# A change to a kernel

A Trainium2 kernel in raw Bass. Each change is traced through the code before it is run; then its result is given, and at the end why.

## The inputs

From the reference program:

~~~python
D_MODEL = 1024
BATCH = 1
SEQ = 1024
DEPTH = 1
DEC_BATCH = 8
DEC_SEQ = 4
PAST_LEN = 1024
PAGE_SIZE = 128
ATT_HEADS = 8
ATT_HEAD_DIM = 64
ATT_QK_W = ATT_HEADS * 2 * ATT_HEAD_DIM
ATT_V_W = ATT_HEADS * 2 * ATT_HEAD_DIM
Q_BLOCK = 128
S5_CH = 16
S5_WIDTH = D_MODEL
S5_GROUPS = S5_WIDTH // S5_CH
S5_STATE = 64
IN_COLS = 2 * ATT_QK_W + ATT_V_W + S5_WIDTH + 2 * D_MODEL
IN_SPLITS = (ATT_QK_W,
             2 * ATT_QK_W,
             2 * ATT_QK_W + ATT_V_W,
             2 * ATT_QK_W + ATT_V_W + S5_WIDTH,
             2 * ATT_QK_W + ATT_V_W + S5_WIDTH + D_MODEL)
PEER_HEADS = 8
PEER_KEY_DIM = 256
PEER_N_KEYS = 128
PEER_N_EXPERTS = PEER_N_KEYS * PEER_N_KEYS
PEER_TOPK = 16
PEER_BLOCK = 128
RMS_EPS = 1e-6
kernel_name = "hybrid_diffattn_s5_peer_step"
~~~

The reference program's inputs, by name, type and shape:

~~~text
x_prompt: float32 [1, 1024, 1024]
x_sample: float32 [8, 4, 1024]
cache_k: float32 [1, 80, 128, 8, 128]
cache_v: float32 [1, 80, 128, 8, 128]
state_s5_re: float32 [1, 8, 64, 64]
state_s5_im: float32 [1, 8, 64, 64]
page_table: int32 [8, 8]
norm_mix_g: float32 [1, 1024]
w_in: float32 [1, 1024, 6144]
lambda_q1: float32 [1, 64]
lambda_k1: float32 [1, 64]
lambda_q2: float32 [1, 64]
lambda_k2: float32 [1, 64]
subln_g: float32 [1, 128]
s5_a_re: float32 [1, 64, 64]
s5_a_im: float32 [1, 64, 64]
s5_log_step: float32 [1, 64]
s5_b_re: float32 [1, 64, 64, 16]
s5_b_im: float32 [1, 64, 64, 16]
s5_c_re: float32 [1, 64, 16, 64]
s5_c_im: float32 [1, 64, 16, 64]
s5_d: float32 [1, 64, 16]
w_glu: float32 [1, 1024, 1024]
b_glu: float32 [1, 1024]
w_proj_att: float32 [1, 1024, 1024]
w_proj_s5: float32 [1, 1024, 1024]
w_out: float32 [1, 1024, 1024]
norm_ffn_g: float32 [1, 1024]
peer_w_query: float32 [1, 1024, 2048]
peer_sub_keys: float32 [1, 8, 2, 128, 128]
peer_u: float32 [1, 16384, 1024]
peer_v: float32 [1, 16384, 1024]
norm_final_g: float32 [1024]
~~~

## The kernel

This version passes the check below. Parts that the changes do not touch are left out, as marked.

~~~python
from contextlib import ExitStack
import math
import numpy as np
import concourse.bass as bass
from concourse import mybir
F32 = mybir.dt.float32
U32 = mybir.dt.uint32
I32 = mybir.dt.int32
ALU = mybir.AluOpType
ACT = mybir.ActivationFunctionType
AX = mybir.AxisListType
P = 128
D = 1024
KC = D // P
SEQ = 1024
NSEQ, NNEW = 8, 4
NS = NSEQ * NNEW
T = SEQ + NS
TT = SEQ // P
NC3 = 3
CW = T // NC3
H = 8
HD = 64
# ... lines 24 to 28 left out
PH, PK, TOPK = 8, 128, 16
# ... lines 30 to 39 left out
START = 1
# ... lines 41 to 43 left out
def hybrid_step(nc, dr, out):
    root = ExitStack()
    with root:
        started = {n: root.enter_context(nc.semaphore(n)) for n in START_AT_ONE}
        def sem(name):
            return started[name] if name in started else root.enter_context(nc.semaphore(name))
# ... lines 50 to 54 left out
        ps = root.enter_context(nc.psum_tensor("ps", [P, 8, 512], F32))
        ident = sbuf(root, "ident", [P, P])
# ... lines 57 to 59 left out
        neg_lam = sbuf(root, "neg_lam", [P, 2])
        arena = sbuf(root, "arena", [P, ARENA])
        def lay(at, shape, dt=F32):
            n = int(np.prod(shape))
            assert at + n <= ARENA, (at, shape)
            flat = arena[:, at:at + n]
            if dt != F32:
                flat = flat.bitcast(dt)
            names = [f"d{i}" for i in range(len(shape))]
            if len(shape) == 1:
                return flat
            return flat.rearrange(f"p ({' '.join(names)}) -> p {' '.join(names)}",
                                  **{m: s for m, s in zip(names[1:], shape[1:])})
        w_in = [sem(f"w_in{k}") for k in range(2)]
        acc_ready = [sem(f"acc_ready{k}") for k in range(2)]
        acc_free = [sem(f"acc_free{k}") for k in range(2)]
        pairs = 0
# ... lines 77 to 86 left out
        def stat_products(pe, i, k, wbuf, moving, pairs):
            pe.wait_ge(w_in[k], i * 16 + 16 * (pairs + 1))
            for c in range(NC3):
                pe.wait_ge(acc_free[k], i * 3 + (3 * pairs + c + 1))
                for kc in range(KC):
                    last = nc.tensor.matmul(ps[:, 3 * k + c, 0:CW], wbuf[:, k, kc * P:(kc + 1) * P],
                                            moving[:, kc, c * CW:(c + 1) * CW],
                                            start=(kc == 0), stop=(kc == KC - 1))
                last.then_inc(acc_ready[k], 1)
# ... lines 96 to 98 left out
        hT = lay(AT_HT, [KC, T])
        if True:
# ... lines 101 to 122 left out
            with nc.Block() as block:
# ... lines 124 to 169 left out
                def _(dve):
# ... lines 171 to 193 left out
                    nc.vector.tensor_scalar(neg_lam[:, 1:2], neg_lam[:, 0:1], -LAM_INIT, None, ALU.add).then_inc(lam_v, 1)
# ... lines 195 to 235 left out
        with nc.Block() as block:
            @block.sync
            def _(sp):
# ... lines 239 to 245 left out
                sp.dma_start(scr_h, hT.rearrange("p c t -> p (c t)")).then_inc(spill, 16)
                sp.wait_ge(spill, 16)
            @block.tensor
            def _(pe):
                n = 0
                for k in range(2):
                    pe.wait_ge(slab_in[k], 16)
                    for s in range(ST8 + NNEW):
# ... lines 254 to 256 left out
                        for kc in range(KC):
                            tok = hT[:, kc, s:SEQ:ST8] if s < ST8 else hT[:, kc, SEQ + s - ST8:T:NNEW]
# ... lines 259 to 276 left out
            def _(act):
                dt_, mag, ang, r2 = sm[:, 3, :], sm[:, 4, :], sm[:, 5, :], sm[:, 6:8, :]
                act.wait_ge(par_in, 112)
                nc.scalar.activation(dt_, sm[:, 2, :], ACT.Exp).then_inc(par_a, 1)
                act.wait_ge(par_v, 1)
                nc.scalar.activation(mag, mag, ACT.Exp).then_inc(par_a, 1)
# ... lines 283 to 285 left out
                for k in range(2):
                    for s in range(ST8 + NNEW):
# ... lines 288 to 291 left out
                        nc.scalar.activation(dst, ps[0:rows, n % 4, :].rearrange("p (g c) -> p g c", c=CH), ACT.Copy).then_inc(u_free, 1)
                        n += 1
                for q in range(G // 4):
                    act.wait_ge(ug_ready, q + 1)
                    nc.scalar.activation(ug[:, 4 * q:4 * q + 4, :].rearrange("p g t -> p (g t)"), ps[:, 4 + q % 3, :],
                                         ACT.Copy).then_inc(ug_free, 1)
                act.wait_ge(ug_ready, G // 4 + 1)
                nc.scalar.activation(ua[0:64].rearrange("p g q -> p (g q)"), ps[0:64, 7, :], ACT.Copy).then_inc(ug_free, 1)
# ... lines 300 to 352 left out
        with nc.Block() as block:
# ... lines 354 to 373 left out
            def _(act):
                for q in range(G // 8):
                    for par_ in range(2):
                        act.wait_ge(k_ready, 2 * q + 2)
                        nc.scalar.activation(kst[0:CH, 8 * q + par_:8 * q + 8:2].rearrange("p g t c -> p g (t c)"),
                                             ps[0:CH, 2 * (q % 2) + par_, :].rearrange("p (g m) -> p g m", g=4),
                                             ACT.Copy).then_inc(k_free, 1)
            @block.vector
            def _(dve):
                dd = lay(AT_HH, [G, CH])[0:CH]
                nc.vector.tensor_tensor(dd, ident[0:CH, 0:CH].unsqueeze(1).broadcast_to([CH, G, CH]),
                                        d_s5[0:CH].unsqueeze(2).broadcast_to([CH, G, CH]), ALU.mult).then_inc(k_d, 1)
                dve.wait_ge(k_d, 1)
                dve.wait_ge(k_free, G // 4)
                nc.vector.tensor_tensor(kst[0:CH, :, 0, :], kst[0:CH, :, 0, :], dd, ALU.add).then_inc(k_d, 1)
# ... lines 389 to 400 left out
        with nc.Block() as block:
            @block.vector
            def _(dve):
# ... lines 404 to 412 left out
                nc.vector.memset(neg_lam[:, 0:1], 1.0).then_inc(w_v, 1)
        NW = 6 * ST8
        with nc.Block() as block:
# ... lines 416 to 443 left out
            def _(act):
                for gp in range(GP):
# ... lines 446 to 449 left out
                    nc.scalar.activation(st4[0:64, gp % 2].rearrange("p r m -> p (r m)"), ps[0:64, gp % 2, 256:512],
                                         ACT.Copy).then_inc(wT_free, 1)
# ... lines 452 to 463 left out
        with nc.Block() as block:
            @block.vector
            def _(dve):
                l_re = pw[:, 8, 0, :].unsqueeze(1).broadcast_to([P, 2, GP])
                l_im = pw[:, 8, 1, :]
                with dve.Fori(0, NCH) as n:
# ... lines 470 to 477 left out
                    nc.vector.tensor_tensor(nxt, nxt, ta, ALU.add).then_inc(rec, 1)
                    dve.wait_ge(rec, n * 4 + 2)
                    nc.vector.tensor_tensor(nxt[:, 0, :], nxt[:, 0, :], tb[:, 0, :], ALU.subtract).then_inc(rec, 1)
                    nc.vector.tensor_tensor(nxt[:, 1, :], nxt[:, 1, :], tb[:, 1, :], ALU.add).then_inc(rec, 1)
# ... lines 482 to 547 left out
        AT_ZT, AT_S5O, AT_MT, AT_WB = 0, AT_TOE, AT_TOE + KC * T, AT_WK
        zT = lay(AT_ZT, [KC, T])
        z_ready, z_free = sem("z_ready"), sem("z_free")
        with nc.Block() as block:
# ... lines 552 to 567 left out
            def _(dve):
# ... lines 569 to 573 left out
                dve.wait_ge(z_ready, 2 * KC + 1)
# ... lines 575 to 578 left out
        wbuf = lay(AT_WB, [2, D])
        gate = lay(AT_WB + 2 * D, [2, NC3, CW])
        mul_t = lay(AT_WB + 2 * D + 2 * NC3 * CW, [CW])
        s5oT = lay(AT_S5O, [KC, T])
        mT = lay(AT_MT, [KC, T])
        gl_ready, gl_used, hT_back = sem("gl_ready"), sem("gl_used"), sem("hT_back")
        chunk = lambda c: slice(c * CW, (c + 1) * CW)
        def one(a):
            return a.rearrange("p a n -> p (a n)")
        NGLU = KC // 2
        with nc.Block() as block:
            @block.sync
            def _(sp):
                sp.dma_start(hT.rearrange("p c t -> p (c t)"), scr_h).then_inc(hT_back, 16)
                stat_loads(sp, wbuf, T_GLU, NGLU, pairs)
                sp.wait_ge(hT_back, 16)
            @block.tensor
            def _(pe):
                with pe.Fori(0, NGLU) as i:
                    for k in range(2):
                        stat_products(pe, i, k, wbuf, zT, pairs)
            @block.scalar
            def _(act):
                with act.Fori(0, NGLU) as i:
                    for k in range(2):
                        for c in range(NC3):
                            act.wait_ge(acc_ready[k], i * 3 + (3 * pairs + c + 1))
                            act.wait_ge(gl_used, START + i * 6)
                            alone(act)
                            nc.scalar.activation(gate[:, k, c, :], ps[:, 3 * k + c, 0:CW], ACT.Sigmoid,
                                                 bias=b_glu[:, bass.ds(i * 2 + k, 1)]).then_inc(acc_free[k], 1)
            @block.vector
            def _(dve):
                with dve.Fori(0, NGLU) as i:
                    for k in range(2):
                        for c in range(NC3):
                            dve.wait_ge(acc_free[k], i * 3 + (3 * pairs + c + 4))
                            m = bass.ds(i * 2 + k, 1)
                            nc.vector.tensor_tensor(one(s5oT[:, m, chunk(c)]), one(zT[:, m, chunk(c)]), gate[:, k, c, :],
# ... lines 618 to 620 left out
        def merge(block, tile0, other, fold, pairs):
            @block.sync
            def _(sp):
                stat_loads(sp, wbuf, tile0, KC, pairs)
            @block.tensor
            def _(pe):
                with pe.Fori(0, KC) as i:
                    stat_products(pe, i, 0, wbuf, hT, pairs)
                    stat_products(pe, i, 1, wbuf, other, pairs)
            @block.scalar
            def _(act):
                with act.Fori(0, KC) as i:
                    for c in range(NC3):
                        act.wait_ge(acc_ready[0], i * 3 + (3 * pairs + c + 1))
                        act.wait_ge(acc_free[1], i * 3 + (3 * pairs + 3))
                        nc.scalar.activation(gate[:, 0, c, :], ps[:, c, 0:CW], ACT.Sigmoid).then_inc(acc_free[0], 1)
            @block.vector
            def _(dve):
                with dve.Fori(0, KC) as i:
                    for c in range(NC3):
                        dve.wait_ge(acc_free[0], i * 3 + (3 * pairs + c + 4))
                        dve.wait_ge(acc_ready[1], i * 3 + (3 * pairs + c + 1))
                        dst = one(mT[:, bass.ds(i, 1), chunk(c)])
                        if not fold:
                            nc.vector.tensor_tensor(dst, ps[:, 3 + c, 0:CW], gate[:, 0, c, :], ALU.mult).then_inc(acc_free[1], 1)
                            continue
                        dve.wait_ge(prod, START + i * 3 + c)
                        nc.vector.tensor_tensor(mul_t, ps[:, 3 + c, 0:CW], gate[:, 0, c, :], ALU.mult).then_inc(acc_free[1], 1)
                        dve.wait_ge(acc_free[1], i * 3 + (3 * pairs + c + 4))
                        nc.vector.tensor_tensor(dst, dst, mul_t, ALU.add).then_inc(prod, 1)
        with nc.Block() as block:
            merge(block, T_GS, s5oT, False, pairs)
        pairs += KC
        attT = lay(0, [KC, T])
        AT_MISC, AT_V = KC * T, AT_MT + KC * T
        vall = lay(AT_V, [TT + 1, D])
        v_slab = lay(AT_WB, [2, KC, 512])
        v_ready, v_free, v_out = sem("v_ready"), sem("v_free"), sem("v_out")
        def token_rows(t):
            return (P if t < TT else NS), slice(t * P, t * P + (P if t < TT else NS))
        with nc.Block() as block:
            @block.sync
            def _(sp):
                for k in range(2):
                    sp.dma_start(v_slab[:, k].rearrange("p a b -> p (a b)"), dr["w_mov"][2 + k]).then_inc(slab_in[k], 16)
                for t in range(TT + 1):
                    rows, tok = token_rows(t)
                    sp.wait_ge(v_free, 2 * t + 2)
                    sp.dma_start(out["v"][tok, :], vall[0:rows, t, :]).then_inc(v_out, 16)
                sp.wait_ge(v_out, 16 * (TT + 1))
            @block.tensor
            def _(pe):
                for k in range(2):
                    pe.wait_ge(slab_in[k], 32)
                for t in range(TT + 1):
                    rows, tok = token_rows(t)
                    for k in range(2):
                        n = 2 * t + k
                        if n >= 8:
                            pe.wait_ge(v_free, n - 7)
                        for kc in range(KC):
                            last = nc.tensor.matmul(ps[0:rows, n % 8, :], hT[:, kc, tok], v_slab[:, k, kc, :],
                                                    start=(kc == 0), stop=(kc == KC - 1))
                        last.then_inc(v_ready, 1)
            @block.scalar
            def _(act):
                for t in range(TT + 1):
                    rows, tok = token_rows(t)
                    for k in range(2):
                        act.wait_ge(v_ready, 2 * t + k + 1)
# ... lines 691 to 697 stand in the diff
        A += 4 * SEQ
        pT = lay(A, [SEQ // P, P])
        A += SEQ
        osb = lay(A, [TT, P])
        A += SEQ
        nmax, lsum, ssq, subln = lay(A, [2, 2]), lay(A + 4, [2, 2]), lay(A + 8, [TT]), lay(A + 16, [1])
        assert A + 17 <= AT_MT
        causal = lay(AT_WB + 2 * D, [P])
        ko = lay(AT_WB + 2 * D + P, [TT + 1, P])
        junk_a = lay(AT_WB + 2 * D + P + 9 * P, [P])
        names = ("ko_ready", "ko_free", "ko_out", "ko_clear", "s_ready", "s_masked", "m_ready", "e_ready", "l_ready", "p_ready",
                 "t_ready", "t_free", "o_ready", "o_free", "ss_ready", "rt_ready", "on_ready", "oT_ready", "oT_free",
# ... lines 710 to 721 stand in the diff
                    col = bass.ds(h * P, P)
                    sp.dma_start(out["k"][0:SEQ, col].rearrange("(t p) n -> p t n", p=P), ko[:, 0:TT, :]).then_inc(ko_out, 16)
                    sp.dma_start(out["k"][SEQ:T, col], ko[0:NS, TT, :]).then_inc(ko_out, 16)
# ... lines 725 to 867 stand in the diff
        vpg = lay(AT_V, [PAGES, D])
        v_new = vall[0:NS, TT, :]
        B = AT_MISC + 2 * T + 512
        qpad = lay(B, [H * (ROWS + 8)])
        es, pTs, o4 = lay(B + 576, [NK]), lay(B + 576 + NK, [PAGES + 1, NS]), lay(B + 576 + NK + 288, [D])
        B += 576 + NK + 288 + D
        sgn, c_new, nm_s, l_s, t_s, first_s = (lay(B + j, [1]) for j in range(6))
        pgs, pgv = lay(B + 8, [NSEQ * PAGES], I32), lay(B + 80, [NSEQ * PAGES], I32)
        ss_s = lay(B + 160, [H])
        kpg, kT = lay(AT_WB, [2, D]), lay(AT_WB + 2 * D, [2, H, P])
        C = AT_WB + 4 * D
        causal_new, pick = lay(C, [NSEQ, NS]), lay(C + 256, [NS])
        osm, osq = lay(C + 288, [H, P]), lay(C + 288 + D, [H, P])
        scr_o = nc.dram_tensor("scr_o", (NS, D), F32, kind="Internal").ap()
        n_phys = dr["cache_k"].shape[0]
        names = ("sc_in", "pg_in", "pgv_in", "vp_in", "q_zero", "qp_ready", "kt_ready", "kt_free", "page_used", "sn_ready",
                 "sn_masked", "mn_ready", "en_ready", "ln_ready", "pn_ready", "ptn_ready", "ptn_free", "on_acc", "on_free",
                 "o_out", "sgn_v")
        (sc_in, pg_in, pgv_in, vp_in, q_zero, qp_ready, kt_ready, kt_free, page_used, sn_ready, sn_masked, mn_ready, en_ready,
         ln_ready, pn_ready, ptn_ready, ptn_free, on_acc, on_free, o_out, sgn_v) = (sem(n) for n in names)
        kp_in = [sem(f"kp_in{k}") for k in range(2)]
        flat_s = ps[0:ROWS, 4:7, :].rearrange("p a n -> p (a n)")
        with nc.Block() as block:
            @block.sync
            def _(sp):
                sp.dma_start(causal_new[0:ROWS].rearrange("p a b -> p (a b)"), dr["causal_new"]).then_inc(sc_in, 16)
                sp.dma_start(pick[0:ROWS, :], dr["pick"]).then_inc(sc_in, 16)
                sp.dma_start(first_s[0:ROWS, :], dr["first"]).then_inc(sc_in, 16)
                sp.dma_start(pgs[0:1, :], dr["pages"]).then_inc(pg_in, 16)
                sp.wait_ge(pg_in, 16)
                with sp.Fori(0, NSEQ) as s:
                    for p in range(PAGES):
# ... lines 900 to 907 left out
            def _(pool):
                pool.dma_start(pgv[0:1, :], dr["pages"]).then_inc(pgv_in, 16)
                pool.wait_ge(pgv_in, 16)
                with pool.Fori(0, NSEQ) as s:
# ... lines 912 to 917 left out
            def _(pe):
                pe.wait_ge(sc_in, 48)
                with pe.Fori(0, NSEQ) as s:
                    def page_scores(p):
                        pe.wait_ge(kt_free, START + s * PAGES + (p + 1))
                        for h in range(H):
                            last = nc.tensor.matmul(flat_s[:, p * P:(p + 1) * P], qpad[:, h * ROWS:(h + 1) * ROWS],
                                                    kT[:, p % 2, h, :], start=(h == 0), stop=(h == H - 1))
# ... lines 926 to 929 left out
                    for p in range(PAGES):
                        pe.wait_ge(kp_in[p % 2], s * 64 + 16 * (p // 2 + 1))
                        pe.wait_ge(kt_free, START + s * PAGES + max(p - 1, 0))
                        for h in range(H):
                            last = nc.tensor.transpose(ps[:, 2 * (p % 2) + h // 4, (h % 4) * P:(h % 4 + 1) * P],
                                                       kpg[:, p % 2, h * P:(h + 1) * P], ident[:, :])
# ... lines 936 to 939 left out
                    for h in range(H):
                        last = nc.tensor.matmul(flat_s[:, SEQ:NK], qpad[:, h * ROWS:(h + 1) * ROWS], ks[:, h, :],
                                                start=(h == 0), stop=(h == H - 1))
# ... lines 943 to 952 left out
                    for h in range(H):
# ... lines 954 to 960 left out
            def _(act):
                with act.Fori(0, NSEQ) as s:
                    for p in range(PAGES):
                        act.wait_ge(kt_ready, START + s * PAGES + (p + 1))
                        act.wait_ge(page_used, START + s * PAGES + max(p - 1, 0))
                        nc.scalar.activation(kT[:, p % 2].rearrange("p h n -> p (h n)"),
                                             ps[:, 2 * (p % 2):2 * (p % 2) + 2, :].rearrange("p a n -> p (a n)"),
                                             ACT.Copy).then_inc(kt_free, 1)
                    act.wait_ge(mn_ready, s + 1)
                    act.wait_ge(ptn_ready, START + s)
                    nc.scalar.activation(es[0:ROWS, :], flat_s[:, 0:NK], ACT.Exp, bias=nm_s[0:ROWS, :],
                                         accum_out=l_s[0:ROWS, :]).then_inc(en_ready, 1)
# ... lines 973 to 976 left out
            def _(dve):
# ... lines 978 to 981 left out
                nc.vector.tensor_scalar(t_s[0:ROWS, :], nl, -1.0, 1.0, ALU.mult, ALU.add).then_inc(sgn_v, 1)
                dve.wait_ge(sgn_v, 1)
                nc.vector.tensor_scalar(sgn[0:ROWS, :], first_s[0:ROWS, :], t_s[0:ROWS, 0:1], nl, ALU.mult, ALU.add).then_inc(sgn_v, 1)
                dve.wait_ge(sgn_v, 2)
                diag = qpad.rearrange("p (h x) -> p h x", x=ROWS + 2 * NNEW)
                with dve.Fori(0, NSEQ) as s:
# ... lines 988 to 994 left out
                    nc.vector.tensor_tensor(new, new, one(causal_new[0:ROWS, bass.ds(s, 1), :]), ALU.add).then_inc(sn_masked, 1)
                    dve.wait_ge(sn_masked, s + 1)
                    nc.vector.tensor_reduce(nm_s[0:ROWS, :], flat_s[:, 0:NK], AX.X, ALU.max, negate=True).then_inc(mn_ready, 1)
                    dve.wait_ge(en_ready, START + s + 1)
                    nc.vector.reciprocal(l_s[0:ROWS, :], l_s[0:ROWS, :]).then_inc(ln_ready, 1)
# ... lines 1000 to 1010 left out
        with nc.Block() as block:
# ... lines 1012 to 1015 left out
            def _(dve):
# ... lines 1017 to 1021 left out
                nc.vector.tensor_reduce(r, q, AX.X, ALU.add).then_inc(n_v, 1)
                dve.wait_ge(n_v, 2)
                nc.vector.tensor_scalar(r, r, 1 / (P * s2), EPS / s2, ALU.mult, ALU.add).then_inc(n_v, 1)
                dve.wait_ge(n_a, 1)
                nc.vector.reciprocal(r, r).then_inc(n_v, 1)
                dve.wait_ge(n_v, 4)
                nc.vector.tensor_tensor(o, o, r.unsqueeze(2).broadcast_to([NS, H, P]), ALU.mult).then_inc(n_v, 1)
# ... lines 1029 to 1035 left out
            def _(act):
# ... lines 1037 to 1039 left out
                nc.scalar.activation(attT[:, :, SEQ:T], ps[:, 0, 0:H * NS].rearrange("p (h t) -> p h t", h=H), ACT.Copy,
                                     scale=subln).then_inc(n_a, 1)
# ... lines 1042 to 1054 left out
        with nc.Block() as block:
            @block.sync
            def _(sp):
                for k in range(2):
                    sp.dma_start(o_slab[:, k].rearrange("p a b -> p (a b)"), dr["w_mov"][4 + k]).then_inc(os_w, 16)
                sp.dma_start(g_row, dr["g_ffn_row"].broadcast_to([P, D])).then_inc(gr_in, 16)
                for t in range(TT + 1):
                    rows, tok = token_rows(t)
                    if t >= 2:
                        sp.wait_ge(x1_ready, t - 1)
                    sp.dma_start(xr[0:rows, t % 2, :], dr["x"][tok, :]).then_inc(x_in[t % 2], 16)
# ... lines 1066 to 1072 left out
                sp.dma_start(scr_x1[SEQ:T, :], x1[0:NS, 0, :]).then_inc(x1_out[0], 16)
                sp.wait_ge(hg_ready, TT + 1)
                sp.dma_start(scr_h2[SEQ:T, :], hg[0:NS, 0, :]).then_inc(x1_out[0], 16)
# ... lines 1076 to 1078 left out
            def _(pe):
                def turn(t):
                    rows, tok = token_rows(t)
# ... lines 1082 to 1088 left out
                for t in range(TT + 1):
                    rows, tok = token_rows(t)
# ... lines 1091 to 1101 left out
            def _(dve):
                dve.wait_ge(gr_in, 16)
                for t in range(TT + 1):
                    rows, tok = token_rows(t)
# ... lines 1106 to 1111 left out
                    nc.vector.tensor_tensor(x1[0:rows, k, :], xr[0:rows, k, :],
                                            ps[0:rows, 2 * k:2 * k + 2, :].rearrange("p a n -> p (a n)"),
                                            ALU.add).then_inc(x1_ready, 1)
                    s = ss6[0:rows, k:k + 1]
                    dve.wait_ge(sq_done, NB + t + 1)
                    nc.vector.tensor_scalar(s, s, 1.0 / D, EPS, ALU.mult, ALU.add).then_inc(ms_done, 1)
                    dve.wait_ge(rt_done, NB + t + 1)
                    nc.vector.reciprocal(s, s).then_inc(rc_done, 1)
# ... lines 1120 to 1129 left out
            def _(act):
                for t in range(TT + 1):
                    rows, tok = token_rows(t)
# ... lines 1133 to 1135 left out
                    nc.scalar.activation(junk6[0:rows, :], x1[0:rows, k, :], ACT.Square, accum_out=s).then_inc(sq_done, 1)
# ... lines 1137 to 1142 left out
                    nc.scalar.activation(hn[0:rows, k, :], x1[0:rows, k, :], ACT.Copy, scale=s).then_inc(xn_done, 1)
        NQ = 2 * PH
# ... lines 1145 to 1150 left out
        A = NQ * T + P + NQ * PK
        def take(shape, dt=F32):
            nonlocal A
            at, A = A, A + int(np.prod(shape))
# ... lines 1155 to 1158 left out
        diag = take([4, P])
# ... lines 1160 to 1179 left out
        def choose_act(act, t, b, h):
# ... lines 1181 to 1187 left out
            nc.scalar.activation(sct.rearrange("p a n -> p (a n)"), ps[:, 6, 0:2 * PK], ACT.Copy).then_inc(sc_done, 1)
# ... lines 1189 to 1195 left out
        def choose_dve(dve, t, h, copied):
# ... lines 1197 to 1220 left out
            flat = cand.rearrange("p a b -> p (a b)")
# ... lines 1222 to 1245 left out
        with nc.Block() as block:
            @block.gpsimd
            def _(pool):
                nc.gpsimd.memset(qp[:, NQ * T:], 0.0).then_inc(pad_zero, 1)
# ... lines 1250 to 1266 left out
            def _(act):
                with act.Fori(0, PH) as i:
                    for c in range(NC3):
                        act.wait_ge(acc_ready[0], i * 3 + (3 * pairs + c + 1))
                        nc.scalar.activation(one(qpT[:, bass.ds(i * 2, 1), chunk(c)]), ps[:, c, 0:CW],
                                             ACT.Copy).then_inc(acc_free[0], 1)
                    for k in range(2):
                        act.wait_ge(acc_free[k], i * 3 + (3 * pairs + 6))
                    choose_act(act, i, 0, i)
            @block.vector
            def _(dve):
                dve.wait_ge(pc_in, 16)
                with dve.Fori(0, PH) as i:
                    for c in range(NC3):
                        dve.wait_ge(acc_ready[1], i * 3 + (3 * pairs + c + 1))
                        nc.vector.tensor_copy(one(qpT[:, bass.ds(i * 2 + 1, 1), chunk(c)]), ps[:, 3 + c, 0:CW]
                                              ).then_inc(acc_free[1], 1)
# ... lines 1284 to 1304 left out
        def gather_act(act, g, col, p, gate_of, pattern, m):
# ... lines 1306 to 1310 left out
            for q in range(PAIR):
                last = nc.scalar.activation(wgt[:, q:q + 1], gate_of[:, bass.ds(col + (PAIR * p + q), 1)], ACT.Copy,
                                            scale=act_out[:, q:q + 1])
            last.then_inc(wgt_d, 1)
            act.wait_ge(wgt_d, n + 1)
            for q in range(PAIR):
                j = PAIR * p + q
                act.wait_ge(slot_free, g * STEP + (j + RING - 3))
                nc.scalar.activation(diag[:, j % 4, 0:m], pattern, ACT.Copy, scale=wgt[:, q:q + 1]).then_inc(diag_d, 1)
# ... lines 1320 to 1328 left out
        def first_act(act, b):
            act.wait_ge(tk_done, START + b * PH + PH)
            act.wait_ge(diag_d, START + b * (PH * STEP))
            nc.scalar.activation(gates_flat, logit_next, ACT.Exp).then_inc(ex_d, 1)
            act.wait_ge(gt_v, b * 3 + 3)
        def first_dve(dve, b):
            dve.wait_ge(ex_d, b + 1)
            nc.vector.tensor_reduce(gsum, gates, AX.X, ALU.add).then_inc(gt_v, 1)
            dve.wait_ge(gt_v, b * 3 + 1)
            nc.vector.reciprocal(gsum, gsum).then_inc(gt_v, 1)
            dve.wait_ge(gt_v, b * 3 + 2)
            nc.vector.tensor_tensor(gates, gates, gsum.unsqueeze(2).broadcast_to([P, PH, TOPK]), ALU.mult).then_inc(gt_v, 1)
# ... lines 1341 to 1360 left out
        def last_act(act, b, rows):
            act.wait_ge(acc_out, START + b + 1)
            nc.scalar.activation(junk_y[0:rows], yo[0:rows], ACT.Square, accum_out=ss8[0:rows]).then_inc(sq_done, 1)
# ... lines 1364 to 1482 left out
def _layouts(a):
# ... lines 1484 to 1496 left out
    w_in = a["w_in"][0]
# ... lines 1498 to 1530 left out
    tok = np.arange(32)
# ... lines 1532 to 1564 left out
~~~

## The check

Each version is built for the chip and then run in the instruction-level simulator with its race detector on. The run must end, and the outputs must be finite and agree with the reference within bounds. A version can fail by a data race, a semaphore race, a deadlock, NaN or inf, wrong values, a read of memory that it has not written, or a refusal by the build. The simulator fills memory that was never written with NaN and refuses most reads of bytes that still belong to an earlier tile. The race detector takes semaphore waits and drains, with what follows from them, as order. Queue order serves between TensorE's matmuls and transposes, except in the row-tile case below; on another engine it does not order a compute instruction's write after an earlier compute instruction's read, whatever the distance. It also counts as data races, when nothing orders them, two engines on one PSUM bank and 32-partition quadrant, reads included; two matmuls from different row tiles of one tiling mode into one bank and quadrant; and two Pool instructions in which different Q7 cores both read or both write the same 16 partitions, the cores being counted from each operand's start partition. A wait on an engine's compute instruction covers its earlier compute instructions. Most reads of SBUF or PSUM bytes last written under another tensor's name are refused, padding included.

## Change 1, to the kernel above

~~~diff
--- before.py
+++ after.py
@@ -691,7 +691,8 @@
                         nc.scalar.activation(vall[0:rows, t, 512 * k:512 * (k + 1)], ps[0:rows, (2 * t + k) % 8, :],
                                              ACT.Copy).then_inc(v_free, 1)
         A = AT_MISC
-        qh, kh = lay(A, [T]), lay(A + T, [T])
+        qk_slots = [(lay(A, [T]), lay(A + T, [T])),
+                    (lay(AT_WB + 2 * D + 11 * P, [T]), lay(AT_WB + 2 * D + 11 * P + T, [T]))]
         qs, ks = lay(A + 2 * T, [H, NS]), lay(A + 2 * T + 256, [H, NS])
         A += 2 * T + 512
         ex = lay(A, [2, 2, SEQ])
@@ -710,12 +711,18 @@
                  "at_in", "qs_ready", "part")
         (ko_ready, ko_free, ko_out, ko_clear, s_ready, s_masked, m_ready, e_ready, l_ready, p_ready, t_ready, t_free,
          o_ready, o_free, ss_ready, rt_ready, on_ready, oT_ready, oT_free, at_in, qs_ready, part) = (sem(n) for n in names)
+        def every_head(eng, head):
+            with eng.Fori(0, H // 2 - 1) as pair:
+                for slot in range(2):
+                    head(pair * 2 + slot, slot, True)
+            head(H - 2, 0, True)
+            head(H - 1, 1, False)
         with nc.Block() as block:
             @block.sync
             def _(sp):
                 sp.dma_start(causal, dr["causal"]).then_inc(at_in, 16)
                 sp.dma_start(subln, dr["subln"]).then_inc(at_in, 16)
-                for k in range(2):
+                for k in (1, 0):
                     stat_load(sp, wbuf, k, dr["w_stat"][T_QK + k])
                 def k_out(h):
                     sp.wait_ge(ko_free, h * 3 + 3)
@@ -725,143 +732,201 @@
                     sp.wait_ge(ko_out, h * 32 + 32)
                     sp.sem_inc(ko_clear, 1)
                 with sp.Fori(0, H - 1) as h:
-                    k_out(h)
-                    for k in range(2):
+                    for k in (1, 0):
                         sp.wait_ge(acc_ready[k], h * 3 + 3 * (pairs + 1))
                         stat_load(sp, wbuf, k, dr["w_stat"][bass.ds(h * 2 + (T_QK + 2 + k), 1)].rearrange("a p n -> (a p) n"))
+                    k_out(h)
                 k_out(H - 1)
             @block.tensor
             def _(pe):
-                def scores(h, i):
-                    n = h * TT + i
-                    if i:
-                        pe.wait_ge(e_ready, h * 16 + 2 * i)
+                def qk_chunk(h, n):
+                    k, c = (1, n) if n < NC3 else (0, n - NC3)
+                    if c == 0:
+                        pe.wait_ge(w_in[k], h * 16 + 16 * (pairs + 1))
+                    if n == NC3:
+                        pe.wait_ge(acc_free[1], h * 3 + (3 * pairs + 6))
+                    elif c:
+                        pe.wait_ge(acc_free[k], h * 3 + (3 * pairs + 3 + c))
+                    for kc in range(KC):
+                        last = nc.tensor.matmul(ps[:, 7, 0:CW], wbuf[:, k, kc * P:(kc + 1) * P],
+                                                hT[:, kc, chunk(c)], start=(kc == 0), stop=(kc == KC - 1))
+                    last.then_inc(acc_ready[k], 1)
+                def k_by_token(h, slot, r):
+                    if r == 0:
+                        pe.wait_ge(acc_free[0], h * 3 + (3 * pairs + 6))
+                    else:
+                        pe.wait_ge(ko_free, h * 3 + r)
+                    for t in range(4 * r, min(4 * r + 4, TT + 1)):
+                        rows, tok = token_rows(t)
+                        last = nc.tensor.transpose(ps[0:rows, 7, (t % 4) * P:(t % 4 + 1) * P], qk_slots[slot][1][:, tok], ident[:, :])
+                    last.then_inc(ko_ready, 1)
+                def scores(h, slot, i, first=False):
+                    qh, kh = qk_slots[slot]
                     for b in range(2):
                         half = slice(64 * b, 64 * b + 64)
+                        if not first:
+                            pe.wait_ge(e_ready, h * 16 + (2 * i + b - 1))
                         for c in range((i // 4) + 1):
                             w = min(512, (i + 1) * P - 512 * c)
                             last = nc.tensor.matmul(ps[:, 2 * b + c, 0:w], qh[half, i * P:(i + 1) * P],
                                                     kh[half, 512 * c:512 * c + w], start=True, stop=True)
-                    last.then_inc(s_ready, 1)
-                with pe.Fori(0, H) as h:
-                    pe.wait_ge(oT_free, START + h * 2)
-                    stat_products(pe, h, 0, wbuf, hT, pairs)
-                    stat_products(pe, h, 1, wbuf, hT, pairs)
-                    for k in range(2):
-                        pe.wait_ge(acc_free[k], h * 3 + (3 * pairs + 6))
-                    for r in range(3):
-                        if r == 2:
-                            pe.wait_ge(ko_free, h * 3 + 1)
-                        for t in range(4 * r, min(4 * r + 4, TT + 1)):
-                            rows, tok = token_rows(t)
-                            last = nc.tensor.transpose(ps[0:rows, 6 + r % 2, (t % 4) * P:(t % 4 + 1) * P], kh[:, tok], ident[:, :])
-                        last.then_inc(ko_ready, 1)
-                    pe.wait_ge(ko_free, h * 3 + 3)
-                    scores(h, 0)
+                        last.then_inc(s_ready, 1)
+                def head(h, slot, more):
                     for i in range(TT):
                         if i + 1 < TT:
-                            scores(h, i + 1)
+                            scores(h, slot, i + 1)
                         pe.wait_ge(p_ready, h * TT + (i + 1))
                         pe.wait_ge(t_free, START + h * TT + i)
                         for j in range(i + 1):
                             last = nc.tensor.transpose(ps[:, 4 + j // 4, (j % 4) * P:(j % 4 + 1) * P],
                                                        ex[:, i % 2, 0, j * P:(j + 1) * P], ident[:, :])
                         last.then_inc(t_ready, 1)
+                        if i == 0:
+                            pe.wait_ge(oT_free, START + h * 2)
+                            pe.wait_ge(ko_free, h * 3 + 3)
+                        if more and i < 2 * NC3:
+                            qk_chunk(h + 1, i)
+                        elif more:
+                            k_by_token(h + 1, 1 - slot, i - 2 * NC3)
                         pe.wait_ge(t_free, START + h * TT + (i + 1))
+                        if i:
+                            pe.wait_ge(o_free, h * TT + i)
                         for j in range(i + 1):
-                            last = nc.tensor.matmul(ps[:, 6 + i // 4, (i % 4) * P:(i % 4 + 1) * P], pT[:, j, :],
+                            last = nc.tensor.matmul(ps[:, 6, 0:P], pT[:, j, :],
                                                     vall[:, j, bass.ds(h * P, P)], start=(j == 0), stop=(j == i))
                         last.then_inc(o_ready, 1)
+                    if more:
+                        k_by_token(h + 1, 1 - slot, 2)
+                        scores(h + 1, 1 - slot, 0)
                     pe.wait_ge(on_ready, h + 1)
                     for r in range(2):
+                        if more and r:
+                            pe.wait_ge(ko_free, h * 3 + 6)
                         for t in range(4 * r, 4 * r + 4):
                             last = nc.tensor.transpose(ps[:, 6 + r, (t % 4) * P:(t % 4 + 1) * P], osb[:, t, :], ident[:, :])
                         last.then_inc(oT_ready, 1)
+                for n in range(2 * NC3):
+                    qk_chunk(0, n)
+                for r in range(3):
+                    k_by_token(0, 0, r)
+                scores(0, 0, 0, first=True)
+                every_head(pe, head)
             @block.scalar
             def _(act):
-                act.wait_ge(at_in, 32)
-                with act.Fori(0, H) as h:
-                    for c in range(NC3):
-                        act.wait_ge(acc_ready[0], h * 3 + (3 * pairs + c + 1))
-                        nc.scalar.activation(qh[:, chunk(c)], ps[:, c, 0:CW], ACT.Copy, scale=HD ** -0.5).then_inc(acc_free[0], 1)
-                    act.wait_ge(ko_clear, START + h)
-                    for r in range(3):
-                        act.wait_ge(ko_ready, h * 3 + (r + 1))
-                        if r < 2:
-                            nc.scalar.activation(ko[:, 4 * r:4 * r + 4].rearrange("p t n -> p (t n)"), ps[:, 6 + r, :],
-                                                 ACT.Copy).then_inc(ko_free, 1)
-                        else:
-                            nc.scalar.activation(ko[0:NS, TT, :], ps[0:NS, 6, 0:P], ACT.Copy).then_inc(ko_free, 1)
-                    def exps(i):
-                        act.wait_ge(m_ready, h * TT + (i + 1))
-                        if i >= 2:
-                            act.wait_ge(t_ready, h * TT + (i - 1))
-                        for b in range(2):
-                            nc.scalar.activation(ex[:, i % 2, b, 0:(i + 1) * P],
-                                                 ps[:, 2 * b:2 * b + 2, :].rearrange("p a n -> p (a n)")[:, 0:(i + 1) * P],
-                                                 ACT.Exp, bias=nmax[:, i % 2, b:b + 1],
-                                                 accum_out=lsum[:, i % 2, b:b + 1]).then_inc(e_ready, 1)
-                    exps(0)
+                def q_in(h, slot, c):
+                    act.wait_ge(acc_ready[0], h * 3 + (3 * pairs + c + 1))
+                    nc.scalar.activation(qk_slots[slot][0][:, chunk(c)], ps[:, 7, 0:CW], ACT.Copy,
+                                         scale=HD ** -0.5).then_inc(acc_free[0], 1)
+                def k_tiles(h, r):
+                    if r == 0:
+                        act.wait_ge(ko_clear, START + h)
+                    act.wait_ge(ko_ready, h * 3 + (r + 1))
+                    if r < 2:
+                        nc.scalar.activation(ko[:, 4 * r:4 * r + 4].rearrange("p t n -> p (t n)"), ps[:, 7, :],
+                                             ACT.Copy).then_inc(ko_free, 1)
+                    else:
+                        nc.scalar.activation(ko[0:NS, TT, :], ps[0:NS, 7, 0:P], ACT.Copy).then_inc(ko_free, 1)
+                def exps(h, i):
+                    for b in range(2):
+                        act.wait_ge(m_ready, h * 16 + (2 * i + b + 1))
+                        nc.scalar.activation(ex[:, i % 2, b, 0:(i + 1) * P],
+                                             ps[:, 2 * b:2 * b + 2, :].rearrange("p a n -> p (a n)")[:, 0:(i + 1) * P],
+                                             ACT.Exp, bias=nmax[:, i % 2, b:b + 1],
+                                             accum_out=lsum[:, i % 2, b:b + 1]).then_inc(e_ready, 1)
+                def head(h, slot, more):
                     for i in range(TT):
+                        if more and NC3 < i <= 2 * NC3:
+                            q_in(h + 1, 1 - slot, i - NC3 - 1)
+                        if more and i == TT - 1:
+                            k_tiles(h + 1, 0)
                         act.wait_ge(t_ready, h * TT + (i + 1))
-                        if i:
-                            act.wait_ge(o_ready, h * TT + i)
                         nc.scalar.activation(pT[:, 0:i + 1, :].rearrange("p j n -> p (j n)"),
                                              ps[:, 4:6, :].rearrange("p a n -> p (a n)")[:, 0:(i + 1) * P],
                                              ACT.Copy).then_inc(t_free, 1)
                         if i + 1 < TT:
-                            exps(i + 1)
+                            exps(h, i + 1)
+                    if more:
+                        k_tiles(h + 1, 1)
+                        k_tiles(h + 1, 2)
                     act.wait_ge(ss_ready, h + 1)
                     nc.scalar.activation(ssq, ssq, ACT.Sqrt).then_inc(rt_ready, 1)
+                    if more:
+                        exps(h + 1, 0)
                     for r in range(2):
                         act.wait_ge(oT_ready, h * 2 + (r + 1))
                         nc.scalar.activation(one(attT[:, bass.ds(h, 1), 512 * r:512 * (r + 1)]), ps[:, 6 + r, :], ACT.Copy,
                                              scale=subln).then_inc(oT_free, 1)
+                act.wait_ge(at_in, 32)
+                for c in range(NC3):
+                    q_in(0, 0, c)
+                for r in range(3):
+                    k_tiles(0, r)
+                exps(0, 0)
+                every_head(act, head)
             @block.vector
             def _(dve):
-                dve.wait_ge(at_in, 32)
-                with dve.Fori(0, H) as h:
-                    for c in range(NC3):
-                        dve.wait_ge(acc_ready[1], h * 3 + (3 * pairs + c + 1))
-                        nc.vector.tensor_copy(kh[:, chunk(c)], ps[:, 3 + c, 0:CW]).then_inc(acc_free[1], 1)
+                def k_in(h, slot, c):
+                    dve.wait_ge(acc_ready[1], h * 3 + (3 * pairs + c + 1))
+                    nc.vector.tensor_copy(qk_slots[slot][1][:, chunk(c)], ps[:, 7, 0:CW]).then_inc(acc_free[1], 1)
+                def samples_in(h, slot):
                     dve.wait_ge(acc_free[0], h * 3 + (3 * pairs + 6))
                     dve.wait_ge(acc_free[1], h * 3 + (3 * pairs + 6))
+                    qh, kh = qk_slots[slot]
                     nc.vector.tensor_copy(one(qs[:, bass.ds(h, 1), :]), qh[:, SEQ:T])
                     nc.vector.tensor_copy(one(ks[:, bass.ds(h, 1), :]), kh[:, SEQ:T]).then_inc(qs_ready, 1)
-                    def maxima(i):
-                        dve.wait_ge(s_ready, h * TT + (i + 1))
-                        both = ps[:, 0:4, :].rearrange("p (b a) n -> p b (a n)", b=2)
-                        diag = both[:, :, i * P:(i + 1) * P]
-                        nc.vector.tensor_tensor(diag, diag, causal.unsqueeze(1).broadcast_to([P, 2, P]),
-                                                ALU.add).then_inc(s_masked, 1)
-                        dve.wait_ge(s_masked, h * TT + (i + 1))
-                        nc.vector.tensor_reduce(nmax[:, i % 2, :], both[:, :, 0:(i + 1) * P], AX.X, ALU.max,
+                def maxima(h, i):
+                    for b in range(2):
+                        n = h * 16 + (2 * i + b + 1)
+                        flat = ps[:, 2 * b:2 * b + 2, :].rearrange("p a n -> p (a n)")
+                        dve.wait_ge(s_ready, n)
+                        diag = flat[:, i * P:(i + 1) * P]
+                        nc.vector.tensor_tensor(diag, diag, causal, ALU.add).then_inc(s_masked, 1)
+                        dve.wait_ge(s_masked, n)
+                        nc.vector.tensor_reduce(nmax[:, i % 2, b:b + 1], flat[:, 0:(i + 1) * P], AX.X, ALU.max,
                                                 negate=True).then_inc(m_ready, 1)
-                    maxima(0)
+                def probabilities(h, i):
+                    dve.wait_ge(e_ready, h * 16 + (2 * i + 2))
+                    nc.vector.reciprocal(lsum[:, i % 2, :], lsum[:, i % 2, :]).then_inc(l_ready, 1)
+                    dve.wait_ge(l_ready, h * 3 * TT + (3 * i + 1))
+                    nc.vector.tensor_tensor(lsum[:, i % 2, :], lsum[:, i % 2, :], neg_lam[:, :], ALU.mult).then_inc(l_ready, 1)
+                    dve.wait_ge(l_ready, h * 3 * TT + (3 * i + 2))
+                    e0, e1 = ex[:, i % 2, 0, 0:(i + 1) * P], ex[:, i % 2, 1, 0:(i + 1) * P]
+                    nc.vector.tensor_scalar(e0, e0, lsum[:, i % 2, 0:1], None, ALU.mult).then_inc(l_ready, 1)
+                    dve.wait_ge(l_ready, h * 3 * TT + (3 * i + 3))
+                    nc.vector.scalar_tensor_tensor(e0, e1, lsum[:, i % 2, 1:2], e0, ALU.mult, ALU.add).then_inc(p_ready, 1)
+                def output_in(h, i):
+                    dve.wait_ge(o_ready, h * TT + (i + 1))
+                    nc.vector.tensor_copy(osb[:, i, :], ps[:, 6, 0:P]).then_inc(o_free, 1)
+                    dve.wait_ge(o_free, h * TT + (i + 1))
+                    nc.vector.tensor_tensor_reduce(junk_a, osb[:, i, :], osb[:, i, :], 1.0, 0.0, ALU.mult, ALU.add,
+                                                   ssq[:, i:i + 1]).then_inc(part, 1)
+                def head(h, slot, more):
                     for i in range(TT):
-                        dve.wait_ge(e_ready, h * 16 + (2 * i + 2))
-                        nc.vector.reciprocal(lsum[:, i % 2, :], lsum[:, i % 2, :]).then_inc(l_ready, 1)
-                        dve.wait_ge(l_ready, h * 3 * TT + (3 * i + 1))
-                        nc.vector.tensor_tensor(lsum[:, i % 2, :], lsum[:, i % 2, :], neg_lam[:, :], ALU.mult).then_inc(l_ready, 1)
-                        dve.wait_ge(l_ready, h * 3 * TT + (3 * i + 2))
-                        e0, e1 = ex[:, i % 2, 0, 0:(i + 1) * P], ex[:, i % 2, 1, 0:(i + 1) * P]
-                        nc.vector.tensor_scalar(e0, e0, lsum[:, i % 2, 0:1], None, ALU.mult).then_inc(l_ready, 1)
-                        dve.wait_ge(l_ready, h * 3 * TT + (3 * i + 3))
-                        nc.vector.scalar_tensor_tensor(e0, e1, lsum[:, i % 2, 1:2], e0, ALU.mult, ALU.add).then_inc(p_ready, 1)
+                        probabilities(h, i)
+                        if more and 1 <= i <= NC3:
+                            k_in(h + 1, 1 - slot, i - 1)
                         if i + 1 < TT:
-                            maxima(i + 1)
-                        dve.wait_ge(o_ready, h * TT + (i + 1))
-                        nc.vector.tensor_copy(osb[:, i, :], ps[:, 6 + i // 4, (i % 4) * P:(i % 4 + 1) * P]).then_inc(o_free, 1)
-                        dve.wait_ge(o_free, h * TT + (i + 1))
-                        nc.vector.tensor_tensor_reduce(junk_a, osb[:, i, :], osb[:, i, :], 1.0, 0.0, ALU.mult, ALU.add,
-                                                       ssq[:, i:i + 1]).then_inc(part, 1)
+                            maxima(h, i + 1)
+                        elif more:
+                            samples_in(h + 1, 1 - slot)
+                        if i:
+                            output_in(h, i - 1)
+                    output_in(h, TT - 1)
                     dve.wait_ge(part, h * TT + TT)
                     s2 = (1.0 - LAM_INIT) ** 2
                     nc.vector.tensor_scalar(ssq, ssq, 1 / (P * s2), EPS / s2, ALU.mult, ALU.add).then_inc(ss_ready, 1)
+                    if more:
+                        maxima(h + 1, 0)
                     dve.wait_ge(rt_ready, h * 2 + 1)
                     nc.vector.reciprocal(ssq, ssq).then_inc(rt_ready, 1)
                     dve.wait_ge(rt_ready, h * 2 + 2)
                     nc.vector.tensor_tensor(osb, osb, ssq.unsqueeze(2).broadcast_to([P, TT, P]), ALU.mult).then_inc(on_ready, 1)
+                dve.wait_ge(at_in, 32)
+                for c in range(NC3):
+                    k_in(0, 0, c)
+                samples_in(0, 0)
+                maxima(0, 0)
+                every_head(dve, head)
         pairs += H
         NK = SEQ + NS
         ROWS = 2 * H * NNEW
~~~

### Trace

1. Hunks in diff order.
 - `qh, kh` become `qk_slots`: slot 0 at the old place, slot 1 at `AT_WB + 2 * D + 11 * P`.
 - `every_head` runs `Fori(0, 3)` over slot pairs, then heads 6 and 7 as constants.
 - sync: weights load in order k=1, 0; `k_out(h)` follows the reloads.
 - tensor: projection, K transposes and the i=0 scores of head h+1 move into head h, all projection in bank 7; output matmuls use bank 6; `s_ready` counts per (i, b).
 - scalar: `q_in`, `k_tiles`, `exps` split; the `o_ready` and `t_ready` (i-1) waits go.
 - vector: `k_in`, `samples_in`, `maxima` per b, `output_in` one step late.

2. Space for slot 1. `ko` runs from +2D+P for 9P, and `junk_a` takes 10P to 11P, so 11P is free. The end is 2048 + 1408 + 2112 = 5568 columns past `AT_WB`. `v_slab` already spans 8192 from `AT_WB` with `hT` and `vall` live, so nothing live is hit. Everything is a view of `arena`, one name. `B` still equals `AT_MISC + 2 * T + 512`.

3. Weights. `w_in[k]` stands at 16·pairs, and the first load makes 16·(pairs+1), which `qk_chunk(0, ·)` awaits. Sync at h=0 waits `acc_ready[1]` >= 3(pairs+1), meaning all K matmuls of head 0 are done, then reloads. Its last trip, h=6, loads head 7. That gives eight loads per buffer, matching `pairs += H`.

4. Bank 7 inside one head. Going by the earlier waits (`c + 4` after an increment), `acc_free` starts 3 ahead.
 - n=1 needs 3pairs+4 (K chunk 0 copied), n=2 needs +5, n=3 needs `acc_free[1]` +6.
 - n=4, 5 need `acc_free[0]` +4, +5; `k_by_token` r=0 needs +6.
 - r=1, 2 need `ko_free` h·3+1, h·3+2.
 Each occupant is therefore copied out before the next. Only n=0 lacks its own wait. Could it hit the transposed output of the previous head? At i=0 stand `pe.wait_ge(oT_free, START + h * 2)` and `pe.wait_ge(ko_free, h * 3 + 3)`, covering both last users. The oT write r=1 waits `ko_free` h·3+6, the third K copy of head h+1; head 7 is covered by its own i=0 wait.

5. Bank 6. Output i waits `o_free` h·8+i, the copy of output i-1; i=0 has the `oT_free` wait. The oT write r=0 follows `on_ready`, which follows all eight copies. No overlap of engines there.

6. Banks 0 to 3. `scores(i, b)` waits `e_ready` h·16+2i+b-1. For i=1, b=0 that is 1, the exponential (0,0). For head h+1, i=0, b=1 it is h·16+16, the last of head h. The first call has no predecessor in this block. Each b, hence each 64-row tile, keeps its own two banks, so no row tiles meet in a bank. DVE's mask and maximum wait `s_ready` n, and ACT waits `m_ready` n with the same n; b=0 and b=1 sit in different banks.

7. Removed wait `o_ready` before the `pT` copy: does the copy overwrite `pT` while output i-1 reads it? ACT waits `t_ready` h·8+i+1, and those transposes are issued after output i-1. The Trainium skill's tensor engine page says matmuls start and complete in program order, so that increment covers it.

8. Removed `t_ready` (i-1) before `exps`: `exps(h, i + 1)` comes after the wait for transposes i, which covers i-1, the last user of that `ex` slot. The `ex` b=1 and `lsum` reads by DVE precede `p_ready`, which those transposes awaited. `nmax` of i is written after `s_ready`, itself behind the exponential of (i-1, b), later on ACT than (i-2, b). `exps(h+1, 0)` reuses slot 0 after transposes 7.

9. Slot reuse. `k_in(h+1)` writes the `kh` that head h-1 used. PE readers precede `acc_ready[1]` in PE order. DVE's own `samples_in(h-1)` reads need more than queue order: DVE's later waits on its own `s_masked` cover them. ACT's `q_in` has waited later `m_ready` values, which cover DVE's reads too. RAW: PE waits `acc_free[1]` +6 at n=3 and `acc_free[0]` +6 at r=0 before transposing or scoring.

10. Deadlock run, head h with more.
 - i=0: PE issues scores(1), transposes, chunk 0, output 0.
 - i=1: DVE does probabilities(1), `k_in` 0, then maxima(2); PE's chunk 1 waits only that `k_in`, and scores(2) was issued before it.
 - i=3: chunk 3 waits `k_in` 2, done right after probabilities(3).
 - i=4: chunk 4 waits `q_in` 0, which ACT runs before its `t_ready` wait. i=5 is alike.
 - i=6: `k_by_token` 0 waits `q_in` 2, run at ACT's i=6 start.
 - i=7: r=1 waits `k_tiles` 0, needing `ko_clear` START+h+1, from `k_out(h)`, independent of head h+1.
 - End: ACT's `k_tiles` 1 and 2 alternate with PE's r=1 and r=2 around output 7, which needs only `t_free` and output 6's copy. DVE then raises `ss_ready`, does maxima(h+1, 0) from PE's scores, and waits `rt_ready`; ACT does the square root before those exponentials. No cycle.

11. Late outputs. `output_in(h, 0)` rewrites `osb` and `ssq` of head h-1: `o_ready` comes after PE's `on_ready` wait and its oT transposes, so DVE's scaling and PE's reads are both done. `part` reaches h·8+8 before `ssq` is scaled. `junk_a` rewrites are ordered by the `o_free` wait, whose increment follows the earlier reduction.

12. Operand rules. Matmul widths are 352 or at most 512, one bank. DVE's mask takes one PSUM input plus SBUF `causal`. Slot 1's 64-row halves match between `qh` and `kh`. Loop indices are affine; constant `h` was already used in `k_out(H - 1)`. The initial values of the semaphores sit in left-out lines but are fixed by unchanged waits.

13. Weighing: nothing found stays open. The riskiest new access is chunk 0 of head h+1 entering bank 7, closed by the `oT_free` and `ko_free` waits at i=0; next is `pT` without `o_ready`, closed by TensorE order. The forecast is a pass.

Verdict before the run: it passes the check (chance of passing: 88 in 100).

### Result

The version passed the check.

## Why change 1 passed

A near version failed with a data race:

~~~text
PsumBankConflict: PSUM bank conflict (core 0): DVE READ(ps) and the earlier PE WRITE(ps) both use PSUM bank 6, partitions 0-31, and nothing orders them: the earlier instruction is PE instruction #2189 and engine DVE is only synchronized with PE instructions through #2177.
Prior Instruction I-3873 :  PE Matmult out=[dt.float32@ps_set+3200:[[4096, 128], [1, 128]]] in=[dt.float32@arena_set:R[PE_tmp_3871][[52900, 128], [1, 128]], dt.float32@arena_set+15296:[[52900, 128], [1, 128]]] start_tensor_calc=False stop_tensor_calc=True tile_size=(128, 128) tile_position=(0, 0)  update:S[o_ready]++1
[cut]
~~~

From that version to this one:

~~~diff
--- before.py
+++ after.py
@@ -790,8 +790,8 @@
                             k_by_token(h + 1, 1 - slot, i - 2 * NC3)
                         pe.wait_ge(t_free, START + h * TT + (i + 1))
-                        if i >= 4:
-                            pe.wait_ge(o_free, h * TT + (i - 3))
+                        if i:
+                            pe.wait_ge(o_free, h * TT + i)
                         for j in range(i + 1):
-                            last = nc.tensor.matmul(ps[:, 6, (i % 4) * P:(i % 4 + 1) * P], pT[:, j, :],
+                            last = nc.tensor.matmul(ps[:, 6, 0:P], pT[:, j, :],
                                                     vall[:, j, bass.ds(h * P, P)], start=(j == 0), stop=(j == i))
                         last.then_inc(o_ready, 1)
@@ -897,5 +897,5 @@
                 def output_in(h, i):
                     dve.wait_ge(o_ready, h * TT + (i + 1))
-                    nc.vector.tensor_copy(osb[:, i, :], ps[:, 6, (i % 4) * P:(i % 4 + 1) * P]).then_inc(o_free, 1)
+                    nc.vector.tensor_copy(osb[:, i, :], ps[:, 6, 0:P]).then_inc(o_free, 1)
                     dve.wait_ge(o_free, h * TT + (i + 1))
                     nc.vector.tensor_tensor_reduce(junk_a, osb[:, i, :], osb[:, i, :], 1.0, 0.0, ALU.mult, ALU.add,
~~~

Bank 6 is where it could most easily have broken. PE writes each head output there and DVE copies it one step late, in `output_in(h, i - 1)`. The line that keeps it right is `pe.wait_ge(o_free, h * TT + i)` under `if i:`. Output i starts only after output i-1 has been copied; for i=0 the `oT_free` wait stands before it.

The near version rotated outputs through four column slots and waited, only from i=4, for `o_free` at `h * TT + (i - 3)`. Byte ranges were thus protected, but the bank was not.

Its message names a PE write at `ps_set+3200`, that is 6·512 + 128, slot 1 of bank 6, incrementing `o_ready`. The operand at 15296 is `pT[:, 1, :]` (8448 + 2112 + 512 + 4096 + 128), so with `stop_tensor_calc=True` this is the last matmul of output 1. The DVE read is likely the copy of output 0, since DVE was synchronised only through PE #2177 and the write is #2189.

The deciding rule is in the check and on the skill's PSUM page: two engines may not use one bank and quadrant at once, even at disjoint columns. One column slot with a wait per output removes the overlap. The wait alone, with the rotating slots kept, was not run.

On a chip. No chip run of this version is shown, and a pass in the simulator leaves that open.

The trace in hindsight. The forecast was right. Step 5 decided it: output i waits `o_free` at h·8+i, the copy of output i-1, which is the order the near version lacked. Step 12 leaves the semaphores' initial values to left-out lines and infers them from unchanged waits; step 4 infers in the same way that `acc_free` starts 3 ahead. The pass settles those two doubts for the simulator, along with the bank 7 hand-over in step 4, the removed `o_ready` and `t_ready` waits in steps 7 and 8, and the deadlock run in step 10.

To carry over. When a copy out of PSUM is deferred so that the next matmul can start early, check that the matmul's wait covers the last read of the whole bank and quadrant; separate column slots in one bank do not keep PE and DVE apart.
